# A change to a kernel

A Trainium2 kernel in raw Bass. Each change is traced through the code before it is run; then its result is given, and at the end why.

## The inputs

From the reference program:

~~~python
D_MODEL = 1024
BATCH = 1
SEQ = 256
DEPTH = 2
N_MIXERS = 2
N_SELF_HEADS = 12
N_MEM_HEADS = 4
HEAD_DIM = 64
SELF_WIDTH = N_SELF_HEADS * HEAD_DIM
MEM_WIDTH = N_MEM_HEADS * HEAD_DIM
MIX_WIDTH = SELF_WIDTH + MEM_WIDTH
N_MEM = 256
D_FF = -(-8 * D_MODEL // (3 * 256)) * 256
FOX_Q_BLOCK = 128
MOBA_BLOCK = 256
MOBA_TOPK = 3
MOBA_Q_CHUNK = 32
N_FOX_LAYERS = (DEPTH + 1) // 2
N_MOBA_LAYERS = DEPTH // 2
FOX_PROJ = 3 * SELF_WIDTH + N_SELF_HEADS + MEM_WIDTH
MOBA_PROJ = 3 * SELF_WIDTH + MEM_WIDTH
NEG = -1e30
RMS_EPS = 1e-6
DEPTH_2 = 1
CHUNK = 64
Q_BLOCK = 128
EPS = 1e-6
MLA_HEADS = 8
QK_NOPE = 64
QK_ROPE = 32
QK_HEAD = QK_NOPE + QK_ROPE
V_HEAD = 64
Q_LORA = 256
KV_LORA = 128
ROPE_THETA = 10000.0
LRU_WIDTH = 1024
LRU_BLOCKS = 8
LRU_BW = LRU_WIDTH // LRU_BLOCKS
CONV_WIDTH = 4
LRU_C = 8.0
PEER_HEADS = 8
N_KEYS = 128
N_EXPERTS = N_KEYS * N_KEYS
PEER_DKEY = 256
PEER_HALF = PEER_DKEY // 2
PEER_TOPK = 16
TOKEN_BLOCK = 128
_drawn_inputs = setup_inputs
def setup_inputs(seed=0):
    out = dict(first_inputs(seed))
    for name, value in second_inputs(seed + 1).items():
        if name != "x":
            out[name + "_2"] = value
    return out
def setup_inputs(seed=0):
    import zlib
    import numpy as np
    out = dict(_drawn_inputs(seed))
    spreads = {}
    factors = {'norm_mix': 3.374,
     'norm_mem': 8.0,
     'b_ada_2': 2.693,
     'norm1_g_2': 8.0,
     'q_a_norm_g_2': 8.0,
     'kv_a_norm_g_2': 8.0,
     'q_norm_g_2': 8.0,
     'k_norm_g_2': 8.0,
     'conv_b_2': 5.206,
     'b_rg_2': 30.474,
     'b_ig_2': 21.498,
     'norm2_g_2': 44.634}
    for name, (base, spread) in spreads.items():
        noise = np.random.default_rng([zlib.crc32(name.encode()), seed]).standard_normal(out[name].shape)
        drawn = base * np.exp(spread * noise) if base else spread * noise
        out[name] = __import__('jax').numpy.asarray(drawn.astype(out[name].dtype))
    for name, factor in factors.items():
        out[name] = (out[name] * factor).astype(out[name].dtype)
    return out
~~~

## The kernel

This version passes the check below. Parts that the changes do not touch are left out, as marked.

~~~python
from contextlib import ExitStack
import numpy as np
import concourse.bass as bass
from concourse import mybir
P = 128
T = 256
NB = T // P
D = 1024
KC = D // P
FF = 2816
NF = FF // P
HEADS = 12
ITEMS = 32
DH = 64
QKH = 96
# ... lines 16 to 58 left out
    order = []
    for layer in range(2):
        at, gate = LAYER_AT[layer], 1 - layer
        first = {"q": at + 4 + gate, "k": at + 10 + gate, "v": at + 16 + gate, "qm": at + 22 + gate, "wo": at + 24 + gate}
        order += list(range(at, at + 4 + gate))
        order += [first[kind] + c for kind, c, _ in FUSED]
        order += list(range(at + PROJ_UNITS[layer], at + PROJ_UNITS[layer] + 3 * NF))
    order += list(range(LAT_AT, WA_AT))
    order += [WA_AT + 3 * pair for pair in range(4)]
    order += [WA_AT + 3 * pair + 1 + o for pair in range(4) for o in range(2)]
    order += list(range(WO2_AT, N_UNITS))
    return order
def tile_banks(layer):
    names = [("km", 0), ("km", 1), ("vm", 1)] + [("gate", 0)] * (1 - layer)
    names += [(kind, c) for kind, c, _ in FUSED if kind != "v" or c % 2]
    return {name: a % 4 for a, name in enumerate(names)}
def second_banks():
    names = [("lat", 0), ("lat", 1), ("lat", 2)] + [("lx", c) for c in range(KC)]
    names += [("uq", a) for a in range(4)] + [("ukv", a) for a in range(4)]
    names += [("gate", c) for c in range(KC)] + [("lru", c) for c in range(KC)]
    for c in range(16):
        names.append(("merge", c))
        if c < 4:
            names += [("qk", 2 * c), ("qk", 2 * c + 1)]
    names += [(kind, c) for kind in ("wa", "wl", "wo") for c in range(KC)]
    return {name: a % 4 for a, name in enumerate(names)}
def group_steps():
    steps, at = [], 0
    for _, _, k in FUSED:
        steps.append(at if k else None)
        at += k
    return steps
QUERY_AT = (2, 6)
EARLY_ROWS = 4
SCORES_AT = 8
NATURAL_AT = (2, 4, 6, 8)
GATE_AT = (10, 12)
LAT_AT = sum(LAYER_TILES) + 2 * PAIRS + 2 * (KC + 3 * NF)
LX_AT = LAT_AT + 3
GATE2_AT = LX_AT + KC
MERGE_AT = GATE2_AT + KC
WA_AT = MERGE_AT + 16
WL_AT = WA_AT + 4
WO2_AT = WL_AT + KC
SPLIT_UNITS = WO2_AT + KC
N_UNITS = SPLIT_UNITS + 16
SIDE = 10
N_UNITS += N_UNITS % DMAU
GROUP_FROM = 4
LATE_GROUPS = 5
LX_TAKEN = sum(LAYER_TILES) + 3
LATENT_TAKEN = LX_TAKEN + KC + 1 + 8
RGIG_TAKEN = LATENT_TAKEN + KC + KC
QUERIES_FROM = RGIG_TAKEN + 16 + 8
SCORES_FROM = QUERIES_FROM + 3
FINAL_TAKEN = SCORES_FROM + 8 * 3 + 4 + 2
COLS = {}
_at = 0
for _name, _n in (("norm_mix0", 8), ("norm_mix1", 8), ("norm_mem0", 8), ("norm_mem1", 8), ("norm_ffn0", 8),
                  ("norm_ffn1", 8), ("norm_final", 8), ("norm1", 8), ("norm2", 8), ("q_a", 2), ("kv_a", 1),
                  ("conv_w", 32), ("conv_b", 8), ("b_rg", 8), ("b_ig", 8), ("lam", 8), ("b_ada", 48),
                  ("b_f", 1)):
    COLS[_name] = _at
    _at += _n
N_COLS = _at
CONST = {}
_at = 0
for _name, _n in (("ident", P), ("ones", T), ("causal", T), ("chunked", T), ("dist", T),
                  ("pick", HEADS * P), ("iota", 16), ("freq", 16)):
    CONST[_name] = _at
    _at += _n
N_CONST = _at
def two_blocks(nc, wstream, x_t, mem_t, cols, const, head_gains, c_rows, positions, w_krope, w_uq, w_ukv,
               w_rg, w_ig, sub_keys, w_ada, expert_u, expert_v, out):
    with ExitStack() as ctx:
        def sb(name, shape, dt=F32):
            return ctx.enter_context(nc.sbuf_tensor(name, shape, dt))
        def beneath(name, shape):
            with nc.sbuf_tensor(name, shape, F32R) as t:
                return [t[:, a] for a in range(shape[1])]
        def sem(name):
            return ctx.enter_context(nc.semaphore(name))
        ring = sb("ring", [P, RING * D])
        X = sb("X", [P, KC, T])
        X2L, = beneath("x2_lo", [P, 1, KC, T])
        XN = sb("XN", [P, KC, T])
        rope_split, = beneath("rope_split", [P, 1, 2, KC, ROPE])
        WKRH, WKRL = rope_split[:, 0], rope_split[:, 1]
        WKR = rope_split
        MEM = sb("MEM", [P, KC, T])
        RECH, = beneath("rec_hi", [P, 1, KC, T])
        SQ = sb("SQ", [P, KC, T])
        attn_split, = beneath("attn_split", [P, 1, 4, KC, T])
        YL, YH = attn_split[:, 2], attn_split[:, 3]
        wide_splits = attn_split[:, 0].rearrange("p c t -> p (c t)")
        MEML, MEMH = beneath("mem_split", [P, 2, KC, T])
        xg_split, = beneath("xg_split", [P, 1, 4 * KC * T])
        XGH = xg_split[:, 4096:4096 + KC * (T + 2)].rearrange("p (c t) -> p c t", c=KC)
        XGL = attn_split[:, 0]
        attn = sb("attn", [P, 4 * KC * T])
        QT = attn[:, 0:2048].rearrange("p (c t) -> p c t", c=KC)
        KT = attn[:, 4096:6144].rearrange("p (c t) -> p c t", c=KC)
        V = attn[:, 6144:8192].rearrange("p (b e) -> p b e", b=NB)
        HT = attn[:, 2048:4096].rearrange("p (c t) -> p c t", c=KC)
        HH = MEMH
        early_splits = beneath("early_splits", [P, 2, 2 * D])
        late_f32r, = beneath("late_f32r", [P, 1, 4, KC, T])
# ... lines 166 to 191 left out
        latw = sb("latw", [P, 2 * MH * QKH + MH * 128])
# ... lines 193 to 195 left out
        gains = sb("gains", [P, 2, QKH])
# ... lines 197 to 199 left out
        wuq = latw[:, 0:2 * MH * QKH].rearrange("p (k e) -> p k e", k=2)
        wukv = latw[:, 2 * MH * QKH:]
# ... lines 202 to 265 left out
        PS = ctx.enter_context(nc.psum_tensor("PS", [P, 8, 512], F32))
# ... lines 267 to 282 left out
        tile_for = {"act": sem("tile_for_act"), "vec": sem("tile_for_vec"), "res": sem("tile_for_residual"),
                    "std": sem("sum_for_std")}
        took = {"act": sem("act_took"), "vec": sem("vec_took"), "res": x_updated, "std": sem("std_ready")}
# ... lines 286 to 325 left out
        def counts():
            awaited, made = {}, {}
            def due(s, k=1):
                awaited[s.name] = awaited.get(s.name, 0) + k
                return awaited[s.name]
            def one(s, k=1):
                made[s.name] = made.get(s.name, 0) + k
                return 1
            def own(s):
                return made[s.name]
# ... lines 336 to 469 left out
        def _(pe):
            due, one, own = counts()
            free = {}
            made = {"act": 0, "vec": 0, "res": 0, "std": 0}
# ... lines 474 to 477 left out
            def handed(bank, by):
                made[by] += 1
                free[bank] = (took[by], made[by])
# ... lines 481 to 487 left out
            def tile_T(bank, by, src, waits=None):
# ... lines 489 to 496 left out
                mm.then_inc(tile_for[by], handed(bank, by))
# ... lines 498 to 506 left out
                for k in range(KC):
                    pe.matmul(out, lo_of(u)[:, k * P:(k + 1) * P], xh[:, k, :], start=False, stop=False)
                for k in range(KC):
                    if lo_waits is not None:
                        pe.wait_ge(lo_waits, due(lo_waits))
                    mm = pe.matmul(out, hi_of(u)[:, k * P:(k + 1) * P], xl[:, k, :], start=False, stop=(k == KC - 1))
                return mm
            def proj(bank, u, x, waits=(None, None)):
                begin(bank)
                mm = split_T(PS[:, bank, 0:T], u, None, x[0], x[1], *waits)
                mm.then_inc(tile_for["act"], handed(bank, "act"))
            def pair_half(bank, u, half, x):
                if half == 0:
                    begin(bank)
                xh, xl = x
                pe.wait_ge(hi_ready, u + 1)
                pe.wait_ge(units_begun, u + 1)
                for b in range(NB):
                    for q in range(4):
                        k = 4 * half + q
                        whi, wlo = (w[:, q * T:(q + 1) * T] for w in (hi_of(u), lo_of(u)))
                        for x, w in ((xh, whi), (xh, wlo), (xl, whi)):
                            first = b == 0 and q == 0 and w is whi and x is xh
                            mm = pe.matmul(PS[:, bank, b * T:(b + 1) * T], x[:, k, b * P:(b + 1) * P], w,
                                           start=first and half == 0, stop=(k == KC - 1 and x is xl), skip_group_check=True)
                            if first:
                                mm.then_inc(split_begun, 1)
                if half:
                    mm.then_inc(tile_for["act"], handed(bank, "act"))
            def norm_sum(bank, src, chunks, k=None, units=ones[:, 0:P]):
                begin(bank)
                for c in range(chunks):
                    if k is None:
                        pe.wait_ge(squared, due(squared))
                    mm = pe.matmul(PS[:, bank, 0:T], units, src[:, c, :], start=(c == 0), stop=(c == chunks - 1))
                mm.then_inc(tile_for["std"], handed(bank, "std"))
            def chunk_sum(bank):
                pe.wait_ge(summed, due(summed, KC - 1))
                begin(bank)
                pe.matmul(PS[:, bank, 0:T], ones[:, 0:P], SQ[:, 0, :], start=True, stop=True).then_inc(
                    tile_for["std"], handed(bank, "std"))
            def keep_busy(times, bank=6):
                for _ in range(times):
                    pe.matmul(PS[:, bank, 0:T], ident, ones, start=True, stop=True)
            def transpose_tile(bank, by, parts):
                begin(bank)
                for q, (src, m, n) in enumerate(parts):
                    mm = pe.transpose(PS[0:n, bank, q * P:q * P + m], src, ident[0:m, 0:m])
                mm.then_inc(tile_for[by], handed(bank, by))
            def group_scores(layer, g):
                pair, b = groups[layer][g]
# ... lines 558 to 563 stand in the diff
                    else:
                        pe.wait_ge(masked, masks_by(layer, g - 1))
                fox = layer == 0 and pair < 6
                rows = [slice(DH * hh, DH * hh + DH) if layer < 2 else slice(0, QKH) for hh in range(2)]
                for hh, r in enumerate(rows):
                    c = pair if layer < 2 else 2 * pair + hh
                    mm = pe.matmul(PS[:, 4 + hh, 0:nk], QT[r, c, b * P:(b + 1) * P], KT[r, c, 0:nk],
                                   start=True, stop=not fox)
                    if not fox:
                        mm.then_inc(scores_ready, 1)
                for hh, r in enumerate(rows):
                    if fox:
                        c0 = CONST["pick"] + (2 * pair + hh) * P
                        mm = pe.matmul(PS[:, 4 + hh, 0:nk], con[r, c0:c0 + P], FT[r, 0:nk], start=False, stop=True)
                        mm.then_inc(scores_ready, 1)
            def group_turn(layer, g):
                pair, b = groups[layer][g]
                nk, base = keys_of(pair, b), group_base[layer]
                pe.wait_ge(p_ready, base + g + 1)
                if g >= 1:
                    pe.wait_ge(pt_copied, base + g)
                out, probs = halves(6, nk), two(PR, g, nk)
                for hh in range(2):
                    for kc in range(nk // P):
                        mm = pe.transpose(out[:, hh, kc * P:(kc + 1) * P], probs[:, hh, kc * P:(kc + 1) * P], ident)
                mm.then_inc(pt_ready, 1)
            def group_values(layer, g):
                pair, b = groups[layer][g]
                nk, base = keys_of(pair, b), group_base[layer]
                pe.wait_ge(pt_copied, base + g + 1)
                if g >= 1:
                    pe.wait_ge(heads_lo, base + g)
                nkc, turned = nk // P, two(PT, g, nk)
                for hh in range(2):
                    h = 2 * pair + hh
                    for kc in range(nkc):
                        mm = pe.matmul(PS[DH * hh:DH * hh + DH, 7, 0:P], V[:, kc, h * DH:(h + 1) * DH],
                                       turned[:, hh, kc * P:(kc + 1) * P], start=(kc == 0), stop=(kc == nkc - 1))
                mm.then_inc(pv_done, 1)
            def attend(layer, now, before, earlier):
                if now is not None:
                    group_scores(layer, now)
                if earlier is not None:
                    group_values(layer, earlier)
                if before is not None:
                    group_turn(layer, before)
            def out_part(bank, u, chunks, first=False, last=False, signal=False):
                pe.wait_ge(hi_ready, u + 1)
                for w, heads in ((hi_of(u), HH), (lo_of(u), HH), (hi_of(u), HL)):
                    if first is False:
                        pe.wait_ge(units_begun, u + 1)
# ... lines 615 to 622 left out
            def first_block(layer):
# ... lines 624 to 628 left out
                taken["km", 0] = made["act"]
# ... lines 630 to 632 left out
                taken["km", 1] = made["act"]
                pair_half(bank["vm", 1], at + 2, 0, mem)
                pair_half(bank["vm", 1], at + 3, 1, mem)
                taken["vm", 0] = made["act"]
# ... lines 637 to 643 left out
                for s, (kind, c, _) in enumerate(FUSED[:-KC]):
# ... lines 645 to 650 left out
                    taken[kind, c] = made["act"]
# ... lines 652 to 658 left out
                    if layer == 0 and (kind, c) == ("v", 0):
# ... lines 660 to 663 left out
                        mm.then_inc(tile_for["vec"], handed(FQ_BANK, "vec"))
# ... lines 665 to 683 left out
                for c in range(HELD + 1):
                    mm = out_part(bank["wo", c], out_at + c, PAIR_ORDER[7 if c < HELD else EARLY:], last=True, signal=c > 0)
                    mm.then_inc(tile_for["res"], handed(bank["wo", c], "res"))
                for c in range(HELD + 1, KC):
# ... lines 688 to 690 left out
                    mm.then_inc(tile_for["res"], handed(bank["wo", c], "res"))
            def feed_forward(layer):
# ... lines 693 to 728 left out
                for by in made:
                    pe.wait_ge(took[by], made[by])
# ... lines 731 to 745 left out
                made["res"] += KC
# ... lines 747 to 810 left out
            free[4] = (rs_copied, 1)
            free[5] = (rs_copied, 2)
            x2 = (X2H, X2L)
            for c in range(KC):
                proj(bank["lx", c], LX_AT + c, x2, (xh_ready, xl_ready) if c == 0 else (None, None))
                if c == 0:
                    pe.wait_ge(rope_hi, 1)
                    pe.wait_ge(rope_lo, 1)
                for b in range(NB):
                    at = 2 * b * ROPE
                    pe.matmul(PS[:, ROPE_BANK, at:at + 2 * ROPE].rearrange("p (s e) -> p s e", s=2),
                              X2H[:, c, b * P:(b + 1) * P], WKR[:, :, c, :],
                              start=b == 0 and c == 0, stop=False, skip_group_check=True)
                    mm = pe.matmul(PS[:, ROPE_BANK, at:at + ROPE], X2L[:, c, b * P:(b + 1) * P], WKRH[:, c, :],
                                   start=False, stop=c == KC - 1, skip_group_check=True)
                if c == KC - 1:
                    mm.then_inc(tile_for["act"], handed(ROPE_BANK, "act"))
                if c == 3:
                    pe.wait_ge(squared, due(squared, 3))
                    norm_sum(4, SQ, 2, k=0)
                    norm_sum(5, SQ[:, 2:3, :], 1, k=0)
            pe.wait_ge(lora_normed, due(lora_normed, 3))
            pe.wait_ge(latent_loaded, 16 * 4)
            for b in range(NB):
                for g in range(2):
                    at = bank["uq", 2 * b + g]
                    begin(at)
                    for k in range(2):
                        mm = pe.matmul(PS[:, at, 0:384], HT[:, 3 + k, b * P:(b + 1) * P],
                                       wuq[:, k, g * 384:(g + 1) * 384], start=(k == 0), stop=(k == 1))
                    mm.then_inc(tile_for["act"], handed(at, "act"))
            for b in range(NB):
                for g in range(2):
                    at = bank["ukv", 2 * b + g]
                    begin(at)
                    mm = pe.matmul(PS[:, at, 0:512], HT[:, 5, b * P:(b + 1) * P], wukv[:, g * 512:(g + 1) * 512],
                                   start=True, stop=True)
                    mm.then_inc(tile_for["act"], handed(at, "act"))
            for c in range(KC):
                proj(bank["gate", c], GATE2_AT + c, x2)
            for c in range(KC):
                at = bank["lru", c]
                pe.wait_ge(conv_ready, due(conv_ready))
                begin(at)
                pe.matmul(PS[:, at, 0:T], wrg[:, c, :], XC[:, c, :], start=True, stop=True)
                mm = pe.matmul(PS[:, at, T:2 * T], wig[:, c, :], XC[:, c, :], start=True, stop=True)
                mm.then_inc(tile_for["act"], handed(at, "act"))
            before, earlier = None, None
            for c in range(16):
                proj(bank["merge", c], MERGE_AT + c, x2)
# ... lines 861 to 870 stand in the diff
            pe.wait_ge(heads_lo, group_base[2] + len(groups[2]))
            for j in range(4):
                u = WA_AT + j
                for o in range(2):
                    at = bank["wa", 2 * j + o]
                    begin(at)
                    if o == 0:
                        pe.wait_ge(hi_ready, u + 1)
                        pe.wait_ge(units_begun, u + 1)
                    for q, (w, low) in enumerate(((hi_of(u), 0), (lo_of(u), 0), (hi_of(u), 4))):
                        for k in range(4):
                            mm = pe.matmul(PS[:, at, 0:T], w[:, (4 * o + k) * P:(4 * o + k + 1) * P], MEMH[:, low + k, :],
                                           start=q == 0 and k == 0, stop=q == 2 and k == 3)
                            if o == 0 and q == 0 and k == 0:
                                mm.then_inc(split_begun, 1)
                    mm.then_inc(tile_for["vec"], handed(at, "vec"))
            for c in range(KC):
                at, u = bank["wl", c], WL_AT + c
                begin(at)
                mm = split_T(PS[:, at, 0:T], u, None, RECH, RECL, *((rech_ready, recl_ready) if c == 0 else (None, None)))
                mm.then_inc(tile_for["vec"], handed(at, "vec"))
            for c in range(KC):
                at, u = bank["wo", c], WO2_AT + c
                begin(at)
                mm = split_T(PS[:, at, 0:T], u, None, YH, YL, *((yh_ready, yl_ready) if c == 0 else (None, None)))
                mm.then_inc(tile_for["res"], handed(at, "res"))
            unit[0] = SPLIT_UNITS
            due(normed, 5 * KC)
            def key_scores(h, bank, blocks=range(NB)):
                begin(bank)
                for b in blocks:
                    for q in range(2):
                        j = 2 * h + q
                        mm = pe.matmul(PS[:, bank, b * T + q * NKEYS:b * T + (q + 1) * NKEYS],
                                       QQ[j][:, b * P:(b + 1) * P], subk[:, j, :], start=True, stop=True)
                mm.then_inc(tile_for["act"], handed(bank, "act"))
            def query(j):
                at = 2 + j % 2
                begin(at)
                if j < SIDE:
                    pe.wait_ge(query_landed[j // 2], 16 * 2)
                    w = side[j]
                else:
                    u = SPLIT_UNITS + j - SIDE
                    pe.wait_ge(unit_landed[u % RING], 16 * (u // RING + 1))
                    w = raw(u)
                for k in range(KC):
                    mm = pe.matmul(PS[:, at, 0:T], w[:, k * P:(k + 1) * P], XN[:, k, :], start=(k == 0), stop=(k == KC - 1))
                mm.then_inc(tile_for["act"], handed(at, "act"))
            def early_query(j, b):
# ... lines 921 to 931 left out
                return made["act"]
            def scores_of(h):
                pe.wait_ge(took["act"], made["act"])
# ... lines 935 to 959 left out
            pe.wait_ge(took["act"], taken)
# ... lines 961 to 967 left out
            pe.wait_ge(took["act"], taken)
            key_scores(0, 6, range(1, 2))
            pe.wait_ge(took["act"], taken + 2)
# ... lines 971 to 976 left out
            pe.wait_ge(took["act"], taken)
# ... lines 978 to 1000 left out
            for k in range(EXPK):
# ... lines 1002 to 1008 left out
                if k in GATE_AT:
# ... lines 1010 to 1013 left out
                    mm.then_inc(tile_for["act"], handed(4 + g, "act"))
# ... lines 1015 to 1018 left out
        def _(act):
# ... lines 1020 to 1031 left out
            def std(bank, width, dst=RS):
                act.wait_ge(tile_for["std"], due(tile_for["std"]))
                act.activation(dst[:], PS[:, bank, 0:T], ACT.Sqrt, bias=EPS, scale=1.0 / width).then_inc(took["std"], 1)
# ... lines 1035 to 1046 left out
            def take(dst, src, func=ACT.Copy, **kw):
                act.wait_ge(tile_for["act"], due(tile_for["act"]))
                act.activation(dst, src, func, **kw).then_inc(took["act"], one(took["act"]))
# ... lines 1050 to 1072 left out
            def forget_gate():
                act.wait_ge(took["act"], own(took["act"]))
# ... lines 1075 to 1082 left out
            def first_block(layer):
# ... lines 1084 to 1089 left out
                take(KT[:, 6, :], tile("km", 0))
# ... lines 1091 to 1096 left out
                take(KT[:, 7, :], tile("km", 1))
# ... lines 1098 to 1100 left out
                take(V[:, :, 768:D], value_tile("vm", 1))
                split_hi(at + 5)
                if layer == 0:
                    split_hi(at + 6)
                    take(FY[:], tile("gate", 0), ACT.Identity, bias=colv("b_f"))
                before, earlier, earliest = None, None, None
                for s, (kind, c, _) in enumerate(FUSED[:-KC]):
# ... lines 1108 to 1116 left out
                    if kind == "q":
                        take(QT[:, c, :], tile("q", c), scale=DH ** -0.5)
                    elif kind == "qm":
                        take(QT[:, 6 + c, :], tile("qm", c), scale=DH ** -0.5)
                    elif kind == "k":
                        take(KT[:, c, :], tile("k", c))
                    elif c % 2:
                        take(V[:, :, (c // 2) * T:(c // 2 + 1) * T], value_tile("v", c))
# ... lines 1125 to 1238 left out
            for c in range(3):
                act.wait_ge(lat_scaled, c + 1)
                act.activation(HT[:, c, :], HT[:, c, :], ACT.Identity, bias=lat_shift[:, c:c + 1]).then_inc(
                    took["act"], one(took["act"]))
            act.wait_ge(took["act"], own(took["act"]))
            squares(HT, chunks=3)
            for c in range(KC):
                split_hi(LX_AT + c + 2)
                act.wait_ge(tile_for["act"], due(tile_for["act"]))
                act.activation(XC[:, c, :], PS[:, bank["lx", c], 0:T], ACT.Identity, scale=colv("conv_w", 24 + c),
                               bias=colv("conv_b", c))
                act.activation(LX[:, c, 3:3 + T], PS[:, bank["lx", c], 0:T], ACT.Copy).then_inc(took["act"], one(took["act"]))
# ... lines 1251 to 1255 left out
                if c == 3:
                    std(4, 2 * P)
                    std(5, P, RM)
            take(KR[:, :, :, :], PS[:, ROPE_BANK, 0:2 * NB * ROPE].rearrange("p (b s e) -> p b s e", b=NB, s=2))
            for b in range(NB):
                for g in range(2):
                    take(QKN[:, b, g * 384:(g + 1) * 384], PS[:, bank["uq", 2 * b + g], 0:384])
            for b in range(NB):
                for g in range(2):
                    src = PS[:, bank["ukv", 2 * b + g], 0:512].rearrange("p (h e) -> p h e", h=4)
                    act.wait_ge(tile_for["act"], due(tile_for["act"]))
                    act.activation(QKN[:, 2 + b, g * 384:(g + 1) * 384].rearrange("p (h e) -> p h e", h=4)[:, :, 0:NOPE],
                                   src[:, :, 0:NOPE], ACT.Copy)
                    act.activation(V[:, b, g * T:(g + 1) * T].rearrange("p (h e) -> p h e", h=4),
                                            src[:, :, NOPE:P], ACT.Copy).then_inc(took["act"], one(took["act"]))
            act.wait_ge(took["act"], own(took["act"]))
            act.activation(soft[:, 0:768], QKN[:, 0, :], ACT.Square).then_inc(qk_squared, 1)
            for c in range(KC):
                split_hi(GATE2_AT + c + 2)
                take(LG[:, c, :], PS[:, bank["gate", c], 0:T], ACT.Gelu_apprx_tanh)
                if c < 3:
                    if c:
                        act.wait_ge(krope_set, c)
                    act.activation(soft[:, (c + 1) * 768:(c + 2) * 768], QKN[:, c + 1, :], ACT.Square).then_inc(qk_squared, 1)
                if c == 5:
                    for q in range(4):
                        act.wait_ge(hsq_ready, due(hsq_ready))
                        act.activation(hs8[:, q, 8:16], hs8[:, q, 0:8], ACT.Sqrt, bias=EPS,
                                       scale=1.0 / QKH).then_inc(hstd_ready, 1)
            for c in range(KC):
                act.wait_ge(tile_for["act"], due(tile_for["act"]))
                act.activation(SQ[:, c, :], PS[:, bank["lru", c], 0:T], ACT.Sigmoid, bias=colv("b_rg", c))
                act.activation(MEM[:, c, :], PS[:, bank["lru", c], T:2 * T], ACT.Sigmoid,
                               bias=colv("b_ig", c)).then_inc(took["act"], one(took["act"]))
            act.wait_ge(took["act"], own(took["act"]))
            act.wait_ge(sp_ready, due(sp_ready))
            def decays(chunks):
                for c in chunks:
                    act.activation(TH[:, c, :], SQ[:, c, :], ACT.Tanh, scale=spl[:, 2, c:c + 1])
                    act.activation(SQ[:, c, :], SQ[:, c, :], ACT.Exp,
                                   scale=spl[:, 3, c:c + 1]).then_inc(decay_ready, one(decay_ready))
            before, earlier, earliest = None, None, None
            for c in range(16):
                if before is not None:
                    group_exps(2, before)
                if earlier is not None:
                    group_turned(2, earlier)
                if earliest is not None:
                    group_heads(2, earliest)
                if c < 4:
                    decays((2 * c, 2 * c + 1))
# ... lines 1307 to 1315 stand in the diff
                if c >= 9:
                    act.wait_ge(rec_ready, due(rec_ready))
                    act.activation(RECH[:, c - 9, :], XC[:, c - 9, :], ACT.Copy).then_inc(rech_ready, 1)
                now = c - LATE_GROUPS if LATE_GROUPS <= c < LATE_GROUPS + len(groups[2]) else None
                before, earlier, earliest = now, before, earlier
            act.wait_ge(rec_ready, due(rec_ready))
            act.activation(RECH[:, KC - 1, :], XC[:, KC - 1, :], ACT.Copy).then_inc(rech_ready, 1)
            for j in range(4):
                split_hi(WA_AT + j + 2)
            for c in range(KC):
                split_hi(WL_AT + c + 2)
                act.wait_ge(y_ready, due(y_ready))
                act.activation(YH[:, c, :], Y[:, c, :], ACT.Copy).then_inc(yh_ready, 1)
            early_table(ACT.Sqrt)
            split_hi(WO2_AT + 2)
            for c in range(KC):
                if c < KC - 1:
                    split_hi(WO2_AT + c + 3)
                act.wait_ge(x_updated, due(x_updated))
                act.activation(SQ[:, c, :], X[:, c, :], ACT.Square).then_inc(residual_squared, 1)
                act.activation(XU[:, c, :, 0:P], X[:, c, :].rearrange("p (b t) -> p b t", b=NB), ACT.Copy,
                               scale=gs2[:, c:c + 1]).then_inc(gained, 1)
            std(7, D)
            def take_query(j):
                take(QQ[j], PS[:, 2 + j % 2, 0:T])
            def take_scores(h):
                take(S[:, h * 512:(h + 1) * 512], PS[:, 6 + h % 2, :])
            def exp_best(n):
                par = n % 2
                act.wait_ge(best_ready, n + 1)
                act.activation(gexp[:, par, 0:EXPK], best2[:, par, :], ACT.Exp, bias=gexp[:, par, 17:18],
                               accum_out=gexp[:, par, 16:17]).then_inc(gexp_ready, 1)
            def weight(i):
                n, k = i // EXPK, i % EXPK
                s = i % 8
                act.wait_ge(dot_ready, i + 1)
                act.activation(gel[:, s:s + 1], dot[:, n % 2, k:k + 1], ACT.Gelu_apprx_tanh).then_inc(gelu_ready, 1)
                if k == 0:
                    act.wait_ge(prob_ready, n + 1)
                act.wait_ge(gelu_ready, i + 1)
                act.activation(wts[:, s:s + 1], gel[:, s:s + 1], ACT.Copy, scale=prob[:, n % 2, k:k + 1]).then_inc(w_ready, 1)
                if i >= 8:
                    act.wait_ge(row_used, i - 7)
                act.wait_ge(w_ready, i + 1)
                act.activation(DIAG[:, i % 8, :], ident, ACT.Copy, scale=wts[:, s:s + 1]).then_inc(diag_ready, 1)
            def shift_query(j, cols, at):
                act.wait_ge(query_scaled, at)
                act.activation(QQ[j][:, cols], QQ[j][:, cols], ACT.Identity,
                               bias=query_shift[:, j:j + 1]).then_inc(took["act"], one(took["act"]))
            for j in range(2):
                shift_query(j, slice(0, P), j + 1)
            take(S[:, 0:T], PS[:, 6, 0:T])
# ... lines 1368 to 1375 left out
            take(S[:, T:2 * T], PS[:, 6, T:2 * T])
# ... lines 1377 to 1383 left out
            for n in range(GROUPS):
                for k in range(EXPK):
# ... lines 1386 to 1391 left out
                    if n == 8 and k - 1 in NATURAL_AT:
                        q = NATURAL_AT.index(k - 1)
                        take(XNAT[:, q // 2, (q % 2) * 512:(q % 2 + 1) * 512], PS[:, 4 + q % 2, :])
                    if n == 8 and k - 1 in GATE_AT:
                        g = GATE_AT.index(k - 1)
                        take(G2[:, g * 512:(g + 1) * 512], PS[:, 4 + g, :])
# ... lines 1398 to 1402 left out
        def _(ve):
            due, one, own = counts()
            slopes = [2.0 ** (-8.0 * (h + 1) / HEADS) for h in range(HEADS)]
            def invert_rms(dst=RS):
                ve.wait_ge(took["std"], due(took["std"]))
# ... lines 1408 to 1471 left out
            def first_block(layer):
# ... lines 1473 to 1484 left out
                for s, (kind, c, _) in enumerate(FUSED[:-KC]):
# ... lines 1486 to 1505 left out
                    if layer == 0 and (kind, c) == ("v", 1):
                        ve.wait_ge(tile_for["vec"], due(tile_for["vec"]))
                        ve.tensor_copy(FQ[:], PS[:, FQ_BANK, 0:T]).then_inc(took["vec"], one(took["vec"]))
                        ve.wait_ge(took["vec"], own(took["vec"]))
# ... lines 1510 to 1542 left out
                for c in range(KC):
                    ve.wait_ge(tile_for["res"], due(tile_for["res"]))
# ... lines 1545 to 1714 left out
            def conv(chunks):
                for c in chunks:
                    ve.wait_ge(took["act"], LX_TAKEN + c + 1)
# ... lines 1718 to 1729 left out
            def head_scale(s):
# ... lines 1731 to 1735 left out
                if s < 2:
                    ve.tensor_scalar(hs8[:, s, 0:8], hs8[:, s, 8:16], QKH ** -0.5, None, ALU.mult).then_inc(vec_step, one(vec_step))
                    ve.tensor_tensor(t[:, :, NOPE:QKH], t[:, :, NOPE:QKH], gains[:, 0, NOPE:QKH].unsqueeze(1).to_broadcast([P, MH, ROPE]),
                                     ALU.mult).then_inc(vec_step, one(vec_step))
                else:
                    ve.tensor_tensor(t, t, hs8[:, s, 8:16].unsqueeze(2).to_broadcast([P, MH, QKH]), ALU.mult).then_inc(vec_step, one(vec_step))
                    ve.wait_ge(vec_step, own(vec_step))
                    ve.tensor_tensor(t, t, gains[:, 1, :].unsqueeze(1).to_broadcast([P, MH, QKH]), ALU.mult).then_inc(vec_step, one(vec_step))
                ve.wait_ge(vec_step, own(vec_step))
                t1, t2 = t[:, :, NOPE:NOPE + 16], t[:, :, NOPE + 16:QKH]
# ... lines 1746 to 1817 left out
                    scale_latent(1)
            scale_latent(2)
            split_lo(LAT_AT + 4)
            ve.wait_ge(rs_copied, 2)
            for c in range(KC):
                ve.scalar_tensor_tensor(X[:, c, :], X[:, c, :], col[:, COLS["norm_final"] + c:COLS["norm_final"] + c + 1], RS[:],
                                        ALU.mult, ALU.mult).then_inc(vec_step, one(vec_step))
                if c == 3:
                    split_lo(LX_AT + 2)
            for c in range(KC):
                ve.memset(LX[:, c, 0:3], 0.0).then_inc(vec_step, one(vec_step))
            ve.wait_ge(vec_step, own(vec_step))
            for c in range(1, KC):
                split_lo(LX_AT + c + 2)
                if c == 4:
                    invert_rms()
                    for k in range(2):
                        ve.scalar_tensor_tensor(HT[:, 3 + k, :], HT[:, k, :], colv("q_a", k), RS[:],
                                                ALU.mult, ALU.mult).then_inc(lora_normed, one(lora_normed))
                    invert_rms(RM)
                    ve.scalar_tensor_tensor(HT[:, 5, :], HT[:, 2, :], colv("kv_a"), RM[:],
                                            ALU.mult, ALU.mult).then_inc(lora_normed, one(lora_normed))
                if c > 4:
                    conv((c - 5,))
            conv((3, 4, 5, 6))
            for c in range(KC):
                split_lo(GATE2_AT + c + 2)
                if c == 0:
                    ve.wait_ge(took["act"], LATENT_TAKEN)
                    for b in range(NB):
                        ve.tensor_tensor(QKN[:, 2 + b, :].rearrange("p (h e) -> p h e", h=MH)[:, :, NOPE:QKH],
                                         KR[:, b, 0, :].unsqueeze(1).to_broadcast([P, MH, ROPE]),
                                         KR[:, b, 1, :].unsqueeze(1).to_broadcast([P, MH, ROPE]),
                                         ALU.add).then_inc(krope_set, one(krope_set))
                if c == 0:
                    conv((7,))
                if c < 4:
                    head_norms(c)
                if c == 4:
                    ve.wait_ge(hsq_ready, own(hsq_ready))
                if c == 6:
                    ve.wait_ge(trig_ready, due(trig_ready))
                    head_scale(0)
                if c == 7:
                    head_scale(1)
            head_scale(2)
            def recurrence_lo(chunks):
                for q in chunks:
                    ve.wait_ge(rech_ready, due(rech_ready))
                    ve.tensor_tensor(RECL[:, q, :], XC[:, q, :], RECH[:, q, :].bitcast(F32), ALU.subtract).then_inc(recl_ready, 1)
            before, earlier, earliest = None, None, None
# ... lines 1869 to 1874 stand in the diff
                    group_normalise(2, before)
                if earliest is not None:
                    group_low(2, earliest)
                if c == 0:
                    head_scale(3)
                if c == 1:
                    ve.wait_ge(took["act"], RGIG_TAKEN)
                if 1 <= c <= 4:
                    q = slice(2 * (c - 1), 2 * c)
                    ve.wait_ge(decay_ready, 2 * c)
                    ve.tensor_tensor(HT[:, q, :], SQ[:, q, :], SQ[:, q, :], ALU.mult).then_inc(vec_step, one(vec_step))
                    ve.wait_ge(vec_step, own(vec_step))
                    ve.scalar_tensor_tensor(TH[:, q, :], HT[:, q, :], 1.0, TH[:, q, :], ALU.add, ALU.mult).then_inc(
                        one_m_ready, one(one_m_ready))
                if 4 <= c < 4 + 4:
                    q = slice(2 * (c - 4), 2 * (c - 4) + 2)
                    ve.tensor_tensor(MEM[:, q, :], MEM[:, q, :], XC[:, q, :], ALU.mult).then_inc(vec_step, one(vec_step))
                if c == 8:
                    ve.wait_ge(root_ready, due(root_ready))
                if c >= 8:
                    q = c - 8
                    if c == 8:
                        ve.wait_ge(vec_step, own(vec_step))
                    ve.tensor_tensor(MEM[:, q, :], MEM[:, q, :], TH[:, q, :], ALU.mult).then_inc(vec_step, one(vec_step))
                    ve.wait_ge(vec_step, own(vec_step))
                    ve.tensor_tensor_scan(TH[:, q, :], SQ[:, q, :], MEM[:, q, :], 0.0, ALU.mult, ALU.add).then_inc(vec_step, one(vec_step))
                    ve.wait_ge(vec_step, own(vec_step))
                    ve.tensor_tensor(XC[:, q, :], TH[:, q, :], LG[:, q, :], ALU.mult).then_inc(rec_ready, one(rec_ready))
                if c >= 13:
                    recurrence_lo(range(2 * (c - 13), 2 * (c - 13) + 2))
                now = c - LATE_GROUPS if LATE_GROUPS <= c < LATE_GROUPS + len(groups[2]) else None
                before, earlier, earliest = now, before, earlier
            split_lo(WA_AT + 1)
            for j in range(4):
                split_lo(WA_AT + j + 2)
                if j in (1, 2):
                    recurrence_lo((5 + j,))
                for q in range(2 * j, 2 * j + 2):
                    ve.wait_ge(tile_for["vec"], due(tile_for["vec"]))
                    ve.scalar_tensor_tensor(Y[:, q, :], MG[q], 1.0, PS[:, bank["wa", q], 0:T],
                                            ALU.add, ALU.mult).then_inc(took["vec"], one(took["vec"]))
            for c in range(KC):
                ve.wait_ge(tile_for["vec"], due(tile_for["vec"]))
                ve.scalar_tensor_tensor(SC[:, c % 2, :], MG[8 + c], 1.0, PS[:, bank["wl", c], 0:T],
                                        ALU.add, ALU.mult).then_inc(took["vec"], one(took["vec"]))
                ve.wait_ge(took["vec"], own(took["vec"]))
                ve.tensor_tensor(Y[:, c, :], Y[:, c, :], SC[:, c % 2, :], ALU.add).then_inc(y_ready, one(y_ready))
                split_lo(WL_AT + c + 2)
                ve.wait_ge(yh_ready, due(yh_ready))
                ve.tensor_tensor(YL[:, c, :], Y[:, c, :], YH[:, c, :].bitcast(F32), ALU.subtract).then_inc(yl_ready, 1)
            for c in range(KC):
                split_lo(WO2_AT + c + 2)
                ve.wait_ge(tile_for["res"], due(tile_for["res"]))
# ... lines 1928 to 1935 left out
            ve.wait_ge(took["std"], due(took["std"]))
# ... lines 1937 to 2068 left out
            ve.wait_ge(took["act"], QUERIES_FROM + 3)
# ... lines 2070 to 2074 left out
            for n in range(GROUPS):
# ... lines 2076 to 2079 left out
                for k in range(EXPK):
# ... lines 2081 to 2086 left out
                    if n == 0 and 3 <= k < 9:
                        if k == 3:
                            ve.wait_ge(took["act"], SCORES_FROM + 3 * 2)
                        for q in range(3 * (k - 3), min(3 * (k - 2), EXPK)):
                            top_part(1, q)
                    elif n == 0 and k >= 9:
                        if k == 9:
                            ve.wait_ge(took["act"], SCORES_FROM + 3 * 3)
                        for q in range(3 * (k - 9), min(3 * (k - 8), EXPK)):
                            top_part(2, q)
                    elif n and n + 2 < GROUPS:
                        if n < 6 and k == 0:
                            ve.wait_ge(took["act"], SCORES_FROM + 3 * (n + 3))
# ... lines 2100 to 2105 left out
                    if n == 9 and k == 8:
                        ve.wait_ge(took["act"], FINAL_TAKEN)
# ... lines 2108 to 2129 left out
    for layer in range(2):
# ... lines 2131 to 2176 left out
def kernel(**inputs):
# ... lines 2178 to 2185 left out
    arrays = {
# ... lines 2187 to 2191 left out
        "head_gains": np.broadcast_to(np.stack([n["q_norm_g_2"][0], n["k_norm_g_2"][0]]), (P, 2, QKH)),
# ... lines 2193 to 2195 left out
        "w_uq": n["w_uq_2"][0].reshape(2, P, MH * QKH).transpose(1, 0, 2),
# ... lines 2197 to 2211 left out
~~~

## The check

Each version is built for the chip and then run in the instruction-level simulator with its race detector on. The run must end, and the outputs must be finite and agree with the reference within bounds. A version can fail by a data race, a semaphore race, a deadlock, NaN or inf, wrong values, a read of memory that it has not written, or a refusal by the build. The simulator fills memory that was never written with NaN and refuses most reads of bytes that still belong to an earlier tile.

## Change 1, to the kernel above

~~~diff
--- before.py
+++ after.py
@@ -558,6 +558,8 @@
                 nk, base = keys_of(pair, b), group_base[layer]
                 if g % 2 == 0:
                     pe.wait_ge(took["act"], pair_taken[layer, pair])
+                if layer == 2 and g == 4:
+                    pe.wait_ge(took["vec"], late_taken)
                 if g >= 1:
                     if layer < 2 and g - 1 < MEM_GROUPS:
                         pe.wait_ge(exp_done, base + g)
@@ -861,10 +863,11 @@
                 if c < 4:
                     pe.wait_ge(qk_normed, due(qk_normed))
                     for g in range(2):
-                        transpose_tile(bank["qk", 2 * c + g], "act",
+                        transpose_tile(bank["qk", 2 * c + g], ("act", "vec")[g],
                                        [(QKN[:, c, (4 * g + h) * QKH:(4 * g + h + 1) * QKH], P, QKH) for h in range(4)])
                     for pair in range(4):
                         pair_taken[2, pair] = made["act"]
+                    late_taken = made["vec"]
                 now = c - LATE_GROUPS if LATE_GROUPS <= c < LATE_GROUPS + len(groups[2]) else None
                 attend(2, now, before, earlier)
                 before, earlier = now, before
@@ -1307,9 +1310,8 @@
                 split_hi(MERGE_AT + c + 2)
                 take(MG[c], PS[:, bank["merge", c], 0:T], ACT.Tanh, scale=0.5)
                 if c < 4:
-                    for g in range(2):
-                        take((QT if c < 2 else KT)[0:QKH, 4 * g:4 * g + 4, (c % 2) * P:(c % 2 + 1) * P],
-                             PS[0:QKH, bank["qk", 2 * c + g], 0:512].rearrange("p (h e) -> p h e", h=4))
+                    take((QT if c < 2 else KT)[0:QKH, 0:4, (c % 2) * P:(c % 2 + 1) * P],
+                         PS[0:QKH, bank["qk", 2 * c], 0:512].rearrange("p (h e) -> p h e", h=4))
                 if c == 4:
                     act.wait_ge(one_m_ready, 4)
                     act.activation(TH[:, :, :], TH[:, :, :], ACT.Sqrt).then_inc(root_ready, 1)
@@ -1869,6 +1871,11 @@
             for c in range(16):
                 if before is not None:
                     group_tops(2, before)
+                if 1 <= c <= 4:
+                    ve.wait_ge(tile_for["vec"], due(tile_for["vec"]))
+                    ve.tensor_copy((QT if c < 3 else KT)[0:QKH, 4:8, ((c - 1) % 2) * P:((c - 1) % 2 + 1) * P],
+                                   PS[0:QKH, bank["qk", 2 * c - 1], 0:512].rearrange("p (h e) -> p h e", h=4)).then_inc(
+                        took["vec"], one(took["vec"]))
                 if c:
                     split_lo(MERGE_AT + c + 1)
                 if before is not None:
~~~

### Trace

1. The diff by hunk.
 - `group_scores`: for layer 2, g == 4, PE also waits `took["vec"] >= late_taken`.
 - PE merge loop: for c < 4 the g == 1 transpose tile is signalled through `tile_for["vec"]` and freed through `took["vec"]`. `late_taken = made["vec"]` is recorded.
 - ACT merge loop: for c < 4 one `take` remains (tile 2c, heads 0:4) instead of two.
 - Vector merge loop: for c = 1..4 a `tensor_copy` takes tile 2c-1, 96 partitions by 4 by 128, into QT (c < 3) or KT, heads 4:8, and increments `took["vec"]`.
 - No hunk touches the constants at the top.

2. Do the tiles match between producer and consumer? PE c=0 makes `("qk",1)`, c=1 makes 3, c=2 makes 5, c=3 makes 7. Vector c=1 reads `2*c-1` = 1 into QT block 0, c=2 reads 3 into QT block 1, c=3 reads 5 into KT block 0, c=4 reads 7 into KT block 1. The old ACT code had QT for tiles 0..3 and KT for 4..7, with column block c % 2. The destinations agree. Both sides carry 512 columns of fp32, and a Vector read of PSUM with an SBUF write is legal.

3. Is the vector semaphore order kept? The layer 0 `FQ` tile raises `tile_for["vec"]` in the first block, the four new ones come next, then the wa and wl tiles. Vector calls `due(tile_for["vec"])` in that same order. Each copy increments `took["vec"]` through `one`, so the later `own(took["vec"])` in the wl loop includes them. PE's `made["vec"]` rises by four through `handed`. These agree.

4. Bank reuse: `handed(bank, "vec")` sets `free[bank]` to `(took["vec"], made["vec"])`, and `transpose_tile` calls `begin(bank)`. The `begin` body is left out, but it is the shared path that the wa tiles already use with "vec". The next user of the bank is therefore held for the vector copy.

5. Can PE read heads 4:8 too early? A layer 2 group uses `c = 2 * pair + hh`, and `g % 2 == 0` selects a new pair, so groups 0..3 use heads 0..3. Group 4 is the first with heads 4 and 5. It waits for `late_taken`, the value after all four vector tiles, and later groups follow it on PE. Groups 0..3 need only ACT's takes, covered by `pair_taken[2, pair]`. That suspicion closes at the added wait.

6. Does the merge loop itself lock? Vector c=1 waits for the PE c=0 transpose, which needs the first `qk_normed`, from `head_scale(0)` before the loop. Vector c=4 needs PE c=3, which needs the fourth `qk_normed`, from `head_scale(3)` at vector c=0, and the low split of `MERGE_AT + 3`, made by vector c=2 with `split_lo(MERGE_AT + c + 1)`. ACT c=4 waits `one_m_ready` 4, raised at vector c=4 after `decay_ready` 8, which ACT raised at its c=3. No cycle appears here.

7. Removed increments: ACT's old loop raised `took["act"]` by 16 merges plus 8 qk takes = 24. The new one raises it by 16 + 4 = 20. Which waits use an absolute number for `took["act"]`? PE uses `made["act"]`, which also falls by four and agrees. Vector uses the constants:
 `QUERIES_FROM = RGIG_TAKEN + 16 + 8`
 `SCORES_FROM = QUERIES_FROM + 3`
 `FINAL_TAKEN = SCORES_FROM + 8 * 3 + 4 + 2`.
 The 8 in `QUERIES_FROM` is exactly the eight qk takes, and it stays.

8. Is the base of that sum exact, so that no slack hides the four? `conv` waits `LX_TAKEN + c + 1`, so LX_TAKEN is the count before the lx tiles. Then KC lx takes, 1 for KR, and 4 uq + 4 ukv give `LATENT_TAKEN = LX_TAKEN + KC + 1 + 8`. Eight gate and eight lru increments give `RGIG_TAKEN`. All of these match the printed ACT code. After the merge loop the true count is now RGIG_TAKEN + 20, while QUERIES_FROM says RGIG_TAKEN + 24. `LATENT_TAKEN` and `RGIG_TAKEN` lie before the change and stay right. The wa, wl and wo loops add nothing to `took["act"]`.

9. Consequence for `ve.wait_ge(took["act"], QUERIES_FROM + 3)`: it now asks for four more ACT increments than before. Whether ACT can reach them without Vector depends on lines 1368 to 1383 and 1937 to 2074, which are left out. `shift_query` waits for `query_scaled`, a possible earlier knot that these lines do not settle. If it passes, the waits `SCORES_FROM + 3 * 2`, `+ 3 * 3` and `+ 3 * (n + 3)` each ask for four more as well.

10. Last absolute wait: at `n == 9 and k == 8` Vector executes `ve.wait_ge(took["act"], FINAL_TAKEN)`. The last terms of FINAL_TAKEN are 4 for the `NATURAL_AT` takes and 2 for the `GATE_AT` takes, both at n == 8 on ACT; the 8 * 3 is used up by n = 5 (`SCORES_FROM + 24`). After ACT's n = 8, k - 1 = 12 the printed code takes no more tiles, so the count stands at FINAL_TAKEN - 4. Could later ACT work supply four? In n = 9 ACT runs `weight(i)`, which waits `dot_ready` from the blocked Vector engine and raises no `took["act"]`. Lines 1386 to 1391 and 1398 to 1402 are unseen, but the constants leave no room for further takes before this wait.

11. Could extra counts come from elsewhere? `took["act"]` is raised by ACT through `take` and the named activations. The new vector copy raises `took["vec"]`, never `took["act"]`. The missing four are not replaced.

12. Could a race come before the hang? The ACT and Vector copies write disjoint heads, 0:4 and 4:8. The vector read of its bank follows `tile_for["vec"]`, attached to the last transpose, and PE matmuls complete in order. The printed lines show no race.

13. Weighing: the tile handoff, bank release and group 4 wait hold. The absolute act counts seen by Vector are four too high, and the last cannot be met at FINAL_TAKEN - 4, on any schedule; an earlier stale wait may stop it sooner, with the same kind of failure. Forecast: Vector blocks for ever, with PE and ACT behind it.

Verdict before the run: it deadlocks (chance of passing: 3 in 100).

### Result

The version deadlocked.

~~~text
DeadlockException: Deadlock detected!
simulate(): machine quiescent with 29 timeline(s) still parked — deadlock:
  core 0 I-10411: parked on SemWait { wait: SyncWait { sync_type: semaphore, id: 207, ant_name: Some("best_ready"), wait_mode: sem_ge_imm, wait_value: Some(1), wait_reg: None }, receive_overhead_ns: 8 }
  core 0 I-14262: parked on SemWait { wait: SyncWait { sync_type: semaphore, id: 132, ant_name: Some("act_took"), wait_mode: sem_ge_imm, wait_value: Some(104), wait_reg: None }, receive_overhead_ns: 7 }
[cut]
~~~

## Trying a fix

Steps 7 to 9 found it: `QUERIES_FROM` still counts 8 QK takes where ACT makes 4. The cut message parks one waiter on `act_took` 104, likely Vector's `QUERIES_FROM + 3`, and another on `best_ready` 1, which ACT awaits in `exp_best`. Correcting the base mends every derived target.

~~~diff
--- before.py
+++ after.py
@@ -110,5 +110,5 @@
 LATENT_TAKEN = LX_TAKEN + KC + 1 + 8
 RGIG_TAKEN = LATENT_TAKEN + KC + KC
-QUERIES_FROM = RGIG_TAKEN + 16 + 8
+QUERIES_FROM = RGIG_TAKEN + 16 + 4
 SCORES_FROM = QUERIES_FROM + 3
 FINAL_TAKEN = SCORES_FROM + 8 * 3 + 4 + 2
~~~

ACT now raises `took["act"]` by 20 in the merge loop, and the constant says 20, so `SCORES_FROM` and `FINAL_TAKEN` fall by four with it and again name the intended takes. The run had already passed the merge loop, so its new handoffs neither deadlocked nor raced there. The risk left is a left-out wait with its own literal count, or a race in the tail that the deadlock hid; both look small. Chance of passing: 94 in 100.

The patched version passed the check.

The passing run confirms the lowered base and shows no second fault behind the deadlock; the patched version was not run on a chip. The patch cures the fault: each derived wait names its own ACT increment again, with no order added and nothing of the change given up. Reading the `act_took` waiter as Vector's was marked likely, since lines around the wait are left out. The printed lines show no other place to mend.

## Why change 1 failed

The rule that decides the case comes from the code: a wait for an absolute count can pass only if that many increments can be made without the waiting engine getting past it, and the count must also cover the increment it stands for, unless other waits give that order. In the first kernel eight QK takes matched the `8`, which kept Vector's later waits exact. A chip would hang too, since the Trainium skill's page on debugging hangs names unsatisfiable semaphore waits as a cause.

The trace in hindsight. The forecast of a deadlock was right. Step 7 decided it and holds, and step 11 confirms that nothing replaces the four increments.

Step 9 left open whether `QUERIES_FROM + 3` already blocks. The message fits that wait, well before `FINAL_TAKEN`, which step 13 had called the stop that cannot be met while allowing an earlier one. Step 10's view that no later takes fill the gap rested partly on the constants rather than on the left-out lines. Steps 4 and 6, on bank release and the order of the merge loop, agree with the patched version, which passed.

To carry over. When a change moves signalled work from one engine's semaphore to another's, recount every absolute threshold on the old semaphore, including those built from constants far from the edit. Counts kept by a running counter follow the change by themselves; hand-summed constants do not.
